# A change to a kernel

A Trainium2 kernel in raw Bass. Each change is traced through the code before it is run; then its result is given, and at the end why.

## The inputs

From the reference program:

~~~python
D_MODEL = 2048
BATCH = 1
SEQ = 256
DEPTH = 2
CHUNK = 64
N_LEFT_CHUNKS = 8
BAND = (N_LEFT_CHUNKS + 1) * CHUNK
A_HEADS = 16
A_HEAD_DIM = 64
A_WIDTH = A_HEADS * A_HEAD_DIM
MAX_REL = 128
N_REL = 2 * MAX_REL + 1
S5_WIDTH = D_MODEL // 2
S5_GROUP = 16
S5_GROUPS = S5_WIDTH // S5_GROUP
S5_STATE = 64
DT_MIN = 0.001
DT_MAX = 0.1
C_HEADS = 16
C_HEAD_DIM = 128
C_WIDTH = C_HEADS * C_HEAD_DIM
Q_BLOCK = 128
EVEN_MIX = A_WIDTH + S5_WIDTH
W_IN_EVEN = 3 * A_WIDTH + S5_WIDTH + A_WIDTH + S5_WIDTH
W_IN_ODD = 3 * C_WIDTH + C_WIDTH + C_HEADS
N_EVEN = (DEPTH + 1) // 2
N_ODD = DEPTH // 2
EPS = 1e-6
N_EVEN_2 = (DEPTH + 1) // 2
N_ODD_2 = DEPTH // 2
NORM_EPS = 1e-6
NEG_INF = -1e30
FORCE_SCORE = 1e30
TINY = 1e-30
D_A = D_MODEL
A_DK = 128
A_HEADS_2 = D_A // 128
A_DV = D_A // A_HEADS_2
A_QK = A_HEADS_2 * A_DK
A_CHUNK = 64
D_B = D_MODEL
B_HEADS = 16
B_DH = D_B // B_HEADS
B_KV = 4
B_HPG = B_HEADS // B_KV
B_KVW = B_KV * B_DH
CMP_LEN = 32
CMP_STRIDE = 16
SEL_LEN = 64
def setup_inputs(seed=0):
    out = dict(first_inputs(seed))
    for name, value in second_inputs(seed + 1).items():
        if name != "x":
            out[name + "_2"] = value
    return out
def setup_inputs(seed=0):
    import zlib
    import numpy as np
    out = dict(_drawn_inputs(seed))
    spreads = {}
    factors = {'norm_even_g': 3.808,
     's5_lambda_re': 64.0,
     's5_lambda_im': 33.88,
     's5_log_dt': 34.128,
     's5_b_re': 47.48,
     's5_b_im': 48.336,
     's5_c_re': 47.368,
     's5_c_im': 48.808,
     'w_glu': 3.265,
     'b_glu': 33.26,
     'norm_odd_g': 8.0}
    for name, (base, spread) in spreads.items():
        noise = np.random.default_rng([zlib.crc32(name.encode()), seed]).standard_normal(out[name].shape)
        drawn = base * np.exp(spread * noise) if base else spread * noise
        out[name] = __import__('jax').numpy.asarray(drawn.astype(out[name].dtype))
    for name, factor in factors.items():
        out[name] = (out[name] * factor).astype(out[name].dtype)
    return out
~~~

## The kernel

This version passes the check below. Parts that the changes do not touch are left out, as marked.

~~~python
from contextlib import ExitStack
import math
import numpy as np
import concourse.bass as bass
from concourse import mybir
F32 = mybir.dt.float32
U32 = mybir.dt.uint32
ALU = mybir.AluOpType
ACT = mybir.ActivationFunctionType
AX_X = mybir.AxisListType.X
P = 128
T = 256
D = 2048
KT = D // P
# ... lines 15 to 22 left out
HEADS = 16
# ... lines 24 to 52 left out
def columns(spec):
    out, at = {}, 0
    for name, width in spec:
        out[name] = (at, width)
        at += width
    return out, at
PARAMS, N_PARAMS = columns([
    ("g_even", KT), ("g_odd", KT), ("g_final", KT), ("g_even2", KT), ("g_odd2", KT), ("g_final2", KT),
    ("lam_re", 32), ("lam_im", 32), ("log_dt", 32), ("d_skip", PAIRS), ("b_glu", PAIRS),
    ("b_forget", 1), ("lb", HEADS), ("gain", HEADS), ("pe_k", CMP_LEN), ("pe_v", CMP_LEN),
    ("rg", RGB * 16)])
RG_COLS = dict(w=0, b=4, ba=5, bi=6, lam=7)
# ... lines 65 to 71 stand in the diff
        self.base, self.n, self.i, self.per = 0, 0, 0, 0
    def mark(self, instruction):
        instruction.then_inc(self.sem, 1)
        self.n += 1
        return instruction
    def settle(self):
        self.eng.wait_ge(self.sem, self.base + self.i * self.per + self.n)
# ... lines 79 to 83 left out
class Load:
    def __init__(self, slot, src, width, freed, others=0):
        self.slot, self.src, self.width, self.freed, self.others = slot, src, width, freed, others
class Phase:
    def __init__(self, turns, units, loads, scratch=()):
        self.turns, self.units, self.loads, self.scratch = turns, units, loads, scratch
class Fast:
    def __init__(self, ph, pairs, kh, first, one_set=False):
        self.ph, self.pairs, self.kh, self.first, self.one_set = ph, pairs, kh, first, one_set
# ... lines 93 to 96 left out
def plan(phases):
    units = 0
# ... lines 99 to 124 left out
def program(nc, a, out):
    with ExitStack() as ctx:
        def sb(name, shape, dt=F32):
            return ctx.enter_context(nc.sbuf_tensor(name, shape, dt))
        def signal(name):
            s = ctx.enter_context(nc.semaphore(name))
            signals.append(s)
            return s
        signals = []
        psum = ctx.enter_context(nc.psum_tensor("psum", [P, 8, 512], F32))
        bank = [psum[:, n, :] for n in range(8)]
# ... lines 136 to 141 left out
        def pcol(name, a0=0, width=None):
            c, w = PARAMS[name]
            return par[:, c + a0:c + a0 + (w - a0 if width is None else width)]
        def ccol(name, a0=0, width=None):
            c, w = CONSTS[name]
            return con[:, c + a0:c + a0 + (w - a0 if width is None else width)]
        ident, ones = ccol("ident"), ccol("ones")
        ssq = sb("ssq", [P, T])
        rstd = sb("rstd", [P, T])
# ... lines 151 to 167 left out
        wide_a = sb("wide_a", [P, 8, T])
# ... lines 169 to 183 left out
        def tiles(name, n):
            return lambda i: a[name][ds(i, 1), n].rearrange("a p n -> (a p) n")
        even1 = Phase(PAIRS, 6, [Load(n, tiles("w_even1", n), SLOT, n + 1) for n in range(4)] +
                      [Load(6, None, 0, 6, 2)] +
                      [Load(n, tiles("w_even1", n), SLOT, n + 1) for n in range(4, 6)])
        glu = Phase(1, 8, [Load(n, tiles("w_glu", n), SLOT, 2 * n + 2) for n in range(4)])
        def four(name, slots):
# ... lines 191 to 197 stand in the diff
        hgrn = Phase(HEADS, 14, [Load((0, 1, 2, 4)[n], tiles("w_hgrn", n), SLOT, (6, 7, 13, 14)[n]) for n in range(4)],
                     (3,))
        gates = Phase(1, 1, [Load(3, tiles("w_gates", 0), KT * 3 * HEADS + P - 3 * HEADS, 1)])
        cmp_in = Phase(GROUPS, 2, [Load((5, 6)[n], tiles("w_cmp_in", n), SLOT, n + 1) for n in range(2)])
        cmp_w1 = Phase(1, 4, [Load((4, 2, 3, 6)[n], tiles("w_cmp1", n), SLOT, n + 1) for n in range(4)] +
                       [Load(9, tiles("w_cmp2", 0), 2 * P, 4)])
        nsa = Phase(GROUPS, 42, [Load(n % 4, tiles("w_nsa", n), SLOT, 7 * (n // 2) + 6 + n % 2) for n in range(12)],
                    (5, 6))
        out3 = Phase(8, 14, four("w_out3", (0, 1, 2, 3)), (5, 6, 8, 9))
        rg = Phase(RGB, 14, [Load(n, tiles("w_rg", n), SLOT, (6, 7, 13, 14)[n]) for n in range(4)] +
                   [Load(7, tiles("w_rgg", 0), 8 * P, 11)])
        first, rest = four("w_out4", (0, 1, 2, 3)), [Load(8 + n, tiles("w_out4b", n), 8 * P, 7 * n + 7)
                                                     for n in range(2)]
        out4 = Phase(4, 14, [first[0], first[1], rest[0], first[2], first[3], rest[1]])
        phases = plan([even1, glu, out1, forget, odd1, out2, hgrn, cmp_in, gates, cmp_w1, nsa, out3,
# ... lines 213 to 216 left out
        fast_odd = Fast(odd1, tuple((2 * n, 2 * n + 1, None) for n in range(4)), 8, 8, True)
# ... lines 218 to 223 left out
        def at(slot, c0, c1):
            if slot < RING:
                return ring[:, slot, c0:c1]
            if slot == 7:
                return ring[:, 6, HALF_SLOT + c0:HALF_SLOT + c1]
            return mix_flat[:, (20, 24)[slot - 8] * T + c0:(20, 24)[slot - 8] * T + c1]
# ... lines 230 to 265 left out
        sums_odd = [sums_in(mix_flat[:, 0:4 * 8 * P], 8)[:, f] for f in range(4)]
# ... lines 267 to 276 left out
        q_two, k_two, v_two, z_two, gate_two = w2, w5, w8, w6[:, 0, :, :], w6[:, 1, :, :]
# ... lines 278 to 283 left out
        raw, raw_last = mix[:, 16:32, :], mix[:, 0:16, :]
# ... lines 285 to 287 left out
        used = ctx.enter_context(nc.semaphore("used"))
# ... lines 289 to 293 left out
        def done(ph, i, unit):
            return ph.base + i * ph.units + unit
        def wait_load(pe, ph, i, n):
            ld = ph.loads[n]
            pe.wait_ge(landed[ld.slot], ld.land0 + i * ld.land_per)
        def tile(ph, n, t):
            return at(ph.loads[n].slot, t * P, (t + 1) * P)
        squares = signal("squares")
        ssq_ready = signal("ssq_ready")
        sum_ready = signal("sum_ready")
        rms_guess = signal("rms_guess")
# ... lines 305 to 310 stand in the diff
        sq_ready = signal("sq_ready")
        x_final = signal("x_final")
        sums_made, forms_made = signal("sums_made"), signal("forms_made")
        first_read, later_read = signal("first_read"), signal("later_read")
        q_ready, k_ready, v_ready = signal("q_ready"), signal("k_ready"), signal("v_ready")
        s_ready = signal("s_ready")
# ... lines 317 to 334 left out
        f_in, f_ln, f_cum, ck_ready = (signal(n) for n in ("f_in", "f_ln", "f_cum", "ck_ready"))
        cum_made = signal("cum_made")
# ... lines 337 to 366 left out
        nc_ = sb("neg_cum", [16, T])
        fl = wide_a[0:16, 0:4, :]
# ... lines 369 to 386 left out
        def after(n):
            return n + CREDIT
# ... lines 389 to 396 left out
        def _(sp):
            def fill(ph, ld, i, first):
# ... lines 399 to 412 left out
                else:
                    back, unit = ld.free_later
                    sp.wait_ge(used, ph.base + (i + back) * ph.units + unit)
                sp.dma_start(at(ld.slot, 0, ld.width), ld.src(i)).then_inc(landed[ld.slot], 16)
# ... lines 417 to 440 left out
        def _(pe):
# ... lines 442 to 450 left out
            def values(ph, i, n, dst, units=1):
# ... lines 452 to 456 left out
                mm.then_inc(used, units)
            def norm(out_n):
                pe.wait_ge(ssq_ready, after(out_n + 1))
                pe.matmul(bank[7][:, 0:T], ones, ssq[:, :], start=True, stop=False)
                pe.wait_ge(tail_squared, after(2 * out_n + 2))
                pe.matmul(bank[7][:, 0:T], ones, sq[:, 1, :], start=False, stop=True).then_inc(sum_ready, 1)
            def norm_pair(out_n):
                pe.wait_ge(ssq_ready, after(out_n + 1))
# ... lines 465 to 477 stand in the diff
                        pe.wait_ge(squares, after(k // 4 + 1))
                    mm = pe.matmul(bank[7][:, 0:T], ones, mix[:, k, :], start=k == 0, stop=k == KT - 1)
                mm.then_inc(sum_ready, 1)
            def block_products(f, i, q, act, sums, sums_needed, late=None, banks_free=(), hooks=(), begun=0,
                               tokens_out=False, last_form=None):
# ... lines 483 to 486 left out
                def run(unit, dst, weight, tokens, new, k0=0, k1=kh):
                    for j in range(k0, k1):
                        stationary, moving = (tokens(j), weight(j)) if tokens_out else (weight(j), tokens(j))
                        mm = pe.matmul(dst, stationary, moving, start=new and j == 0,
# ... lines 491 to 504 left out
                pe.wait_ge(first_read, after(2 * g))
# ... lines 506 to 511 left out
                pe.wait_ge(later_read, after(5 * g - 1))
                run(2, second, form(0), lambda j: sums[1][:, j], True, 0, upto)
                pe.wait_ge(later_read, after(5 * g))
# ... lines 515 to 530 left out
                pe.wait_ge(later_read, after(5 * g + 1))
                run(4, second, block(2), lambda j: sums[2][:, j], False)
                pe.wait_ge(first_read, after(2 * g + 1))
# ... lines 534 to 537 left out
                pe.wait_ge(later_read, after(5 * g + 2))
                run(6, second, form(2), lambda j: act(1, j, later), False)
                pe.wait_ge(sums_made, after(sums_needed))
                pe.wait_ge(later_read, after(5 * g + 3))
# ... lines 542 to 643 left out
            unscaled(lambda k: tile(even1, 0, k), bank[0][:, 0:T], raw, 0)
# ... lines 645 to 649 left out
                if b > 3:
                    pe.wait_ge(glu_t, after(b - 3))
                if b % 2 == 0:
                    wait_load(pe, glu, 0, b // 2)
                glu_block(b, 7 if b < 3 else 0, 8)
            pe.wait_ge(o_used, after(PAIRS))
# ... lines 656 to 663 stand in the diff
                s_base = 2 * PAIRS
                def scores():
                    k_pair = fast_odd.number(i, 1)
                    pe.wait_ge(first_read, after(2 * k_pair + 2))
                    pe.wait_ge(later_read, after(5 * k_pair + 5))
                    for e in range(2):
                        causal_scores(bank[3 + e], k_two[:, e, :], q_two[:, e, :]).then_inc(s_ready, 1)
# ... lines 671 to 673 left out
                def mix_values():
                    v_pair = fast_odd.number(i, 2)
                    pe.wait_ge(o_used, after(PAIRS + i))
                    pe.wait_ge(first_read, after(2 * v_pair + 2))
                    pe.wait_ge(later_read, after(5 * v_pair + 5))
                    for e in range(2):
                        pe.wait_ge(pt_used, after(s_base + 2 * i + e + 1))
                        o = bank[7][:, e * T:(e + 1) * T]
                        pe.matmul(o, v_two[:, e, 0:P], probT[:, e, 0:T], start=True, stop=False)
# ... lines 683 to 694 stand in the diff
                block_products(fast_odd, i, 1, of_h, sums_odd, 12)
                block_products(fast_odd, i, 2, of_h, sums_odd, 12, None, (), ((3, scores),), 0, True)
                block_products(fast_odd, i, 3, of_h, sums_odd, 12, None, (),
                               ((3, lambda: turn(0)), (4, lambda: turn(1)), (6, mix_values)))
            two_heads(0, True)
            with pe.Fori(1, TWO_HEADS) as i:
# ... lines 701 to 732 left out
            def attend(j):
                v_pair = fast_h.number(j, 1)
                pe.wait_ge(att_ready, after(j + 1))
                pe.wait_ge(first_read, after(2 * v_pair + 2))
                pe.wait_ge(later_read, after(5 * v_pair + 5))
# ... lines 738 to 755 left out
            def head(i, first, second=False):
                f_pair = fast_h.number(i, 0)
                if first:
# ... lines 759 to 766 left out
                    pe.wait_ge(first_read, after(2 * f_pair + 2))
                    values(hgrn, 0, 2, bank[0])
                    pe.wait_ge(later_read, after(5 * f_pair + 5))
# ... lines 770 to 785 left out
            pe.wait_ge(first_read, after(2 * last_pair + 2))
# ... lines 787 to 789 left out
            pe.wait_ge(later_read, after(5 * last_pair + 5))
# ... lines 791 to 833 left out
            def all_read(i, q):
                g = fast_nsa.number(i, q)
                pe.wait_ge(first_read, after(2 * g + 2))
                pe.wait_ge(later_read, after(5 * g + 5))
# ... lines 838 to 885 left out
            def rg_block(i, first):
# ... lines 887 to 897 left out
                def plain(n, dst, units):
# ... lines 899 to 901 left out
                    mm.then_inc(used, units)
# ... lines 903 to 920 left out
        def _(s):
            st = Steps(s, step_sem["act"])
            def norm(n, loaded=True):
                if not loaded:
                    st.mark(s.activation(unused[:, :], ccol("ones", 0, 1), ACT.Abs_reciprocal_sqrt))
                st.settle()
                s.wait_ge(sum_ready, after(n + 1))
                s.activation(rstd[:, :], bank[7][:, 0:T], ACT.Abs_reciprocal_sqrt, bias=ccol("eps"), scale=1.0 / D)\
                    .then_inc(rms_guess, 1)
            def norm_pair():
# ... lines 931 to 933 left out
                s.activation(rstd[:, :], nv, ACT.Abs_reciprocal_sqrt).then_inc(rms_guess, 1)
                s.wait_ge(final_mean, after(1))
                s.activation(sq[:, 0, :], ssq[:, :], ACT.Abs_reciprocal_sqrt).then_inc(final_guess, 1)
            def keep_raw(block, g, dst):
                s.activation(dst, block, ACT.Copy, scale=g).then_inc(raw_ready, 1)
            def first_reads(f, i, q, dst, added=None, between=None):
                n_pair = f.number(i, q)
                s.wait_ge(used, done(f.ph, i, 7 * q + 1))
                s.wait_ge(later_read, after(5 * n_pair - 1))
                s.activation(kept, bank[f.bank(q)][:, 0:P], ACT.Copy).then_inc(first_read, 1)
                if between is not None:
                    between()
                s.wait_ge(used, done(f.ph, i, 7 * q + 5))
                if added is not None:
                    s.wait_ge(x_added, after(added))
                s.activation(dst[:, 0, 0:P], bank[f.bank(q)][:, 0:P], ACT.Copy).then_inc(first_read, 1)
            def block_reads(f, turns, first, x_before, tail=None, g=None, x_raw=None, scaled=None,
                            between=None):
# ... lines 952 to 960 left out
                def turn(n, final, between=None):
                    i = first + n
                    for q in range(2):
# ... lines 964 to 967 left out
                        if final and q:
                            for c in range(2):
# ... lines 970 to 978 left out
                                if scaled is not None:
                                    square = s.activation(sq_scaled[:, c, :], one(x, k), ACT.Square,
                                                          scale=scaled[:, k])
# ... lines 982 to 1003 left out
            s.activation(s5t[:, 0, :], pcol("log_dt"), ACT.Exp).then_inc(s5_act, 1)
            s.wait_ge(sp_in, after(1))
            st.mark(s.activation(rgt[:, 1, :], rgt[:, 0, :], ACT.Exp, scale=-1.0))
            s.activation(lbt[:, 1, :], lbt[:, 0, :], ACT.Exp).then_inc(sp_exp, 1)
            s.wait_ge(s5_mid, after(1))
            s.activation(s5[:, 0, 0:32], s5t[:, 1, :], ACT.Exp).then_inc(s5_act, 1)
# ... lines 1010 to 1019 left out
            with s.Fori(0, PAIRS) as i:
                s.wait_ge(used, done(even1, i, 1))
                s.wait_ge(first_scaled, after(1))
                s.wait_ge(y_used, after(i))
                s.activation(uT[:, :], bank[0][:, 0:T], ACT.Copy).then_inc(u_ready, 1)
                s.wait_ge(used, done(even1, i, 2))
                s.activation(qT[:, :], bank[1][:, 0:T], ACT.Copy, scale=64 ** -0.5).then_inc(q_ready, 1)
# ... lines 1027 to 1033 left out
                s.wait_ge(used, done(even1, i, 3))
                s.activation(kT[:, :], bank[0][:, 0:T], ACT.Copy).then_inc(k_ready, 1)
                s.wait_ge(used, done(even1, i, 4))
                s.activation(vN[:, :], bank[1][:, 0:T], ACT.Copy).then_inc(v_ready, 1)
# ... lines 1038 to 1041 left out
                s.wait_ge(used, done(even1, i, 5))
                s.activation(gate[:, :], bank[0][:, 0:T], ACT.Tanh, scale=0.5).then_inc(za_tanh, 1)
                for e in range(2):
                    s.wait_ge(pt_ready, after(2 * i + e + 1))
                    s.activation(probT[:, e, :], bank[HEAD_BANKS[e]][:, 0:384], ACT.Copy).then_inc(pt_used, 1)
                s.wait_ge(used, done(even1, i, 6))
                s.activation(sq[:, 0, :], bank[1][:, 0:T], ACT.Tanh, scale=0.5).then_inc(zb_tanh, 1)
                s.wait_ge(gelu_in, after(i + 1))
                s.activation(sq[:, 1, :], w4[:, 1, :], ACT.Tanh, scale=GELU_S).then_inc(gelu_t, 1)
            for b in range(8):
                s.wait_ge(used, done(glu, 0, b + 1))
                s.wait_ge(glu_mixed, after(b - 1))
                s.activation(sq[:, b % 2, :], bank[GLU_BANKS[b % 4]][:, 0:T], ACT.Tanh, bias=bgh[:, b:b + 1], scale=0.5)\
# ... lines 1055 to 1060 stand in the diff
            s.activation(fl[:, 3, :], fl[:, 2, :], ACT.Ln, bias=ccol("ones", 0, 1)[0:16, :]).then_inc(f_ln, 1)
            def two_heads(i, first):
                if not first:
                    first_reads(fast_odd, i, 0, q_two)
                first_reads(fast_odd, i, 1, k_two)
                first_reads(fast_odd, i, 2, v_two)
                for e in range(2):
                    s.wait_ge(m_ready, after(2 * PAIRS + 2 * i + e + 1))
                    exps(score[:, e, :], prob[:, e, :], [nmax[:, e, t:t + 1] for t in range(2)],
                         [psums[:, e, t:t + 1] for t in range(2)], P ** -0.5).then_inc(e_ready, 1)
                z_pair = fast_odd.number(i, 3)
                s.wait_ge(used, done(odd1, i, 22))
                s.wait_ge(later_read, after(5 * z_pair - 1))
                s.activation(kept, bank[0][:, 0:P], ACT.Copy).then_inc(first_read, 1)
                for e in range(2):
                    s.wait_ge(pt_ready, after(2 * PAIRS + 2 * i + e + 1))
                    s.activation(probT[:, e, :], bank[5 + e][:, 0:384], ACT.Copy).then_inc(pt_used, 1)
                s.wait_ge(used, done(odd1, i, 26))
                s.activation(z_two[:, 0, 0:P], bank[0][:, 0:P], ACT.Copy).then_inc(first_read, 1)
                s.wait_ge(first_read, after(2 * z_pair + 2))
                s.wait_ge(later_read, after(5 * z_pair + 5))
                s.activation(gate_two, z_two, ACT.Tanh, scale=0.5).then_inc(z_tanh, 1)
# ... lines 1083 to 1086 left out
            block_reads(fast2, 4, 0, 8, 1, g_both, raw_last, pcol("g_final"))
            norm_pair()
            def gate_of(j):
                g_pair = fast_h.number(j, 1)
                s.wait_ge(first_read, after(2 * g_pair + 2))
                s.wait_ge(later_read, after(5 * g_pair + 5))
                s.wait_ge(hq_used, after(j + 1))
                s.activation(gate[:, :], value_gate[:, 1, :], ACT.Tanh, scale=0.5).then_inc(hg_tanh, 1)
            def mixed(j):
                s.wait_ge(ht_ready, after(j + 1))
                s.activation(mix[:, ds(j, 1), :].rearrange("p a t -> p (a t)"), bank[4][:, 0:T], ACT.Copy,
                             scale=lbt[:, 3, ds(j, 1)]).then_inc(h_mixed, 1)
# ... lines 1099 to 1123 left out
            def guess_of():
                st.settle()
                s.activation(stat[:, 2, :, 0], stat[:, 1, :, 0], ACT.Exp, scale=-0.5).then_inc(ho_guess, 1)
            def forget_exp(i):
                s.wait_ge(hf_in, after(i + 1))
                s.activation(w2[:, 1, :], w2[:, 0, :], ACT.Exp, scale=-1.0).then_inc(hf_exp, 1)
            def query_gate(i):
                s.wait_ge(later_read, after(5 * fast_h.number(i, 0) + 5))
                s.wait_ge(hg_used, after(i))
                s.activation(gate[:, :], fq[:, 1, :], ACT.Tanh, scale=0.5).then_inc(hq_tanh, 1)
            def forget_logs(i):
                s.wait_ge(hf_split, after(i + 1))
                st.mark(s.activation(w8[:, 0, :], w4[:, 0, :], ACT.Ln))
                s.activation(w8[:, 1, :], w4[:, 1, :], ACT.Ln, scale=1.0 / SPLIT).then_inc(hf_ln, 1)
# ... lines 1138 to 1142 left out
            def decays_high(i):
                s.wait_ge(span_ready, after(12 * i + 12))
                s.activation(wide_b[:, 4:8, :], wide_a[:, 4:8, :], ACT.Exp).then_inc(decay_ready, 1)
            def first_head():
# ... lines 1147 to 1150 left out
                s.wait_ge(used, done(hgrn, 0, 8))
                s.activation(value_gate[:, 0, :], bank[0][:, 0:T], ACT.Copy).then_inc(first_read, 2)
                decays_low(0)
                s.wait_ge(used, done(hgrn, 0, 14))
                s.activation(value_gate[:, 1, :], bank[1][:, 0:T], ACT.Copy).then_inc(later_read, 5)
# ... lines 1156 to 1158 left out
            def head(i, second):
# ... lines 1160 to 1167 left out
                def between():
# ... lines 1169 to 1188 left out
            def keep_inputs(i):
                for n in range(2):
                    s.wait_ge(used, done(cmp_in, i, n + 1))
                    s.activation(wide_b[:, ds(i + 4 * n, 1), :].rearrange("p a t -> p (a t)"), bank[n][:, 0:T],
                                 ACT.Copy).then_inc(ckv_ready, 1)
# ... lines 1194 to 1197 left out
            s.wait_ge(used, done(gates, 0, 1))
# ... lines 1199 to 1201 left out
            for n in range(2):
                s.wait_ge(used, done(cmp_w1, 0, 2 * n + 2))
# ... lines 1204 to 1206 left out
            def keep_turned(i, e):
# ... lines 1208 to 1210 left out
                for b in range(2):
                    s.activation(probT[:, b, :], bank[5 + b][:, 0:384], ACT.Copy).then_inc(pt_used, 1)
# ... lines 1213 to 1221 left out
            def gates_of(i, q, heads):
                g = fast_nsa.number(i, q)
                s.wait_ge(first_read, after(2 * g + 2))
                s.wait_ge(later_read, after(5 * g + 5))
                for e in heads:
                    s.wait_ge(z_used, after(g_base + 4 * i + e - 1))
                    s.activation(head_gate[e % 2][:, :], zs[e // 2][:, e % 2, :], ACT.Tanh, scale=0.5).then_inc(z_tanh, 1)
            def keep_compressed():
                s.wait_ge(c_out, after(1))
                s.activation(Kc[:, :], bank[4][:, 0:GROUPS * NCMP], ACT.Copy).then_inc(c_kept, 1)
# ... lines 1232 to 1254 left out
            def root(i):
                s.wait_ge(rg_v, after(i + 1))
                s.activation(w6[:, 0, :, :], w3[:, :, :], ACT.Sqrt, scale=0.25).then_inc(rg_s, 1)
            def rg_block(i, first):
# ... lines 1259 to 1262 left out
                if not first:
                    first_reads(fast_rg, i, 0, xpad[:, :, 4:T + 4], None, lambda: root(i - 1))
                    s.wait_ge(used, done(rg, i, 8))
                    s.wait_ge(later_read, after(5 * z_pair - 1))
                    s.activation(kept, bank[3][:, 0:P], ACT.Copy).then_inc(first_read, 1)
# ... lines 1268 to 1274 left out
                s.activation(w5[:, :, :], w5[:, :, :], ACT.Exp, scale=-1.0).then_inc(rg_log, 1)
                s.wait_ge(rg_mixed, after(i))
                if not first:
                    s.wait_ge(used, done(rg, i, 12))
                    s.activation(z_rg[:, 0, 0:P], bank[3][:, 0:P], ACT.Copy).then_inc(first_read, 1)
# ... lines 1280 to 1286 left out
                s.wait_ge(first_read, after(2 * z_pair + 2))
                s.wait_ge(later_read, after(5 * z_pair + 5))
                s.activation(z_gate, z_rg, ACT.Tanh, scale=0.5).then_inc(rgg_tanh, 1)
# ... lines 1290 to 1297 left out
        def _(g):
# ... lines 1299 to 1302 left out
            with g.Fori(0, PAIRS) as i:
                for t in range(4):
# ... lines 1305 to 1307 left out
                    g.tensor_tensor(states5(t, 1), w9[:, 0, :], w8[:, 1, :], ALU.subtract).then_inc(state_ready, 1)
            g.wait_ge(con_in, 16)
            g.wait_ge(cum_made, after(1))
            g.dma_start(cum_row, nc_[:, :]).then_inc(cum_out, 16)
            g.wait_ge(cum_out, 16)
            rows = cum_row.rearrange("(e n) t -> n e t", e=2)
            g.dma_start(cum_two, rows[0:1].to_broadcast([P, 2, T])).then_inc(cum_in, 16)
# ... lines 1315 to 1323 left out
            with g.Fori(0, TWO_HEADS - 1) as i:
                masks(i)
                g.wait_ge(ck_ready, after(4 * i + 4))
                g.dma_start(cum_two, rows[ds(i + 1, 1)].to_broadcast([P, 2, T])).then_inc(cum_in, 16)
            masks(TWO_HEADS - 1)
            def high_spans(i):
# ... lines 1330 to 1338 left out
                g.tensor_tensor(dv[:, :, 0, :], last, bv[:, :, 0, :], ALU.subtract).then_inc(span_ready, 1)
# ... lines 1340 to 1390 left out
        def _(v):
            st = Steps(v, step_sem["dve"])
            def then(instruction):
                st.mark(instruction)
                st.settle()
# ... lines 1396 to 1413 left out
            def scale(x_raw, first=None):
                for k, n in ((0, 1), (1, 1), (2, 2), (4, 2), (6, 2), (8, 4), (12, 4)):
                    v.tensor_tensor(h[:, k:k + n, :], x_raw[:, k:k + n, :],
                                    rstd[:, :].unsqueeze(1).to_broadcast([P, n, T]), ALU.mult).then_inc(h_ready, n)
                    if k == 6 and first is not None:
                        v.wait_ge(used, done(first, 0, 1))
                        v.tensor_tensor(bank[0][:, 0:T], bank[0][:, 0:T], rstd[:, :], ALU.mult)\
                            .then_inc(first_scaled, 1)
            def sums(dst, lo, hi, before, only=range(4)):
                at_ = lambda x, n: x[:, :, n * P:(n + 1) * P]
                for n in only:
                    if n == 0:
                        ins = v.tensor_tensor(dst[0], at_(lo, 1), at_(hi, 1), ALU.add)
                    elif n == 1:
                        v.wait_ge(sums_made, after(before + 1))
                        ins = v.tensor_tensor(dst[1], dst[0], at_(lo, 0), ALU.subtract)
                    elif n == 2:
                        ins = v.tensor_tensor(dst[2], at_(lo, 1), at_(lo, 0), ALU.subtract)
                    else:
                        v.wait_ge(sums_made, after(before + 2))
                        ins = v.tensor_tensor(dst[3], at_(hi, 0), dst[1], ALU.subtract)
                    ins.then_inc(sums_made, 1)
            def three_forms(f, i, q, first=False):
# ... lines 1437 to 1439 left out
                if not first:
                    v.wait_ge(used, done(f.ph, i, 7 * q - 4))
# ... lines 1442 to 1454 left out
            def fourth_form(f, i, q, first=False):
# ... lines 1456 to 1459 left out
                if not first:
                    v.wait_ge(used, done(f.ph, i, 7 * q - 1))
# ... lines 1462 to 1470 left out
            def first_sum(f, i, q):
                g = f.number(i, q)
                v.wait_ge(used, done(f.ph, i, 7 * q + 2))
                v.wait_ge(first_read, after(2 * g + 1))
                v.wait_ge(later_read, after(5 * g))
                v.tensor_tensor(part_b, bank[f.bank(q) + 1][:, 0:P], kept, ALU.add).then_inc(later_read, 1)
            def two_sums(f, i, q, dst):
                g = f.number(i, q)
                second, third = (bank[f.bank(q) + n][:, 0:P] for n in (1, 2))
                v.wait_ge(used, done(f.ph, i, 7 * q + 4))
                v.tensor_tensor(part_c, second, kept, ALU.add).then_inc(later_read, 1)
                v.wait_ge(later_read, after(5 * g + 2))
                v.tensor_tensor(dst[:, 1, P:T], third, part_c, ALU.add).then_inc(later_read, 1)
            def three_sums(f, i, q, dst):
                first_sum(f, i, q)
                two_sums(f, i, q, dst)
            def fourth_sum(f, i, q, dst):
                v.wait_ge(used, done(f.ph, i, 7 * q + 6))
                v.tensor_tensor(dst[:, 0, P:T], bank[f.bank(q) + 1][:, 0:P], kept, ALU.add).then_inc(later_read, 1)
            def fifth_sum(f, i, q, dst):
                v.wait_ge(used, done(f.ph, i, 7 * q + 7))
                v.tensor_tensor(dst[:, 1, 0:P], bank[f.bank(q) + 2][:, 0:P], part_b, ALU.add).then_inc(later_read, 1)
            def combine(f, i, q, more, block, tail, between=None, scaled=False, final=False, early=None):
# ... lines 1494 to 1514 left out
                if final:
                    v.wait_ge(first_read, after(2 * g + 2))
                    v.wait_ge(later_read, after(5 * g + 4))
# ... lines 1518 to 1524 left out
                    v.wait_ge(later_read, after(5 * g + 5))
# ... lines 1526 to 1533 left out
                v.wait_ge(first_read, after(2 * g + 2))
                v.wait_ge(later_read, after(5 * g + 5))
# ... lines 1536 to 1579 left out
            v.tensor_tensor(g_both[:, :], pcol("g_final"), pcol("g_even2"), ALU.mult).then_inc(g_made, 1)
# ... lines 1581 to 1583 left out
            v.tensor_tensor(lbt[:, 0, :], pcol("lb"), pcol("lb"), ALU.subtract).then_inc(sp_in, 1)
# ... lines 1585 to 1616 left out
            for k in range(KT):
                if k % 4 == 0:
                    v.wait_ge(x_in[k // 4], 16)
                v.tensor_scalar(raw[:, k, :], x[:, k, :], pcol("g_even", k, 1), None, ALU.mult).then_inc(raw_ready, 1)
# ... lines 1621 to 1653 left out
            with v.Fori(0, PAIRS) as i:
# ... lines 1655 to 1695 left out
                for e in range(2):
                    bias = ring[:, 6, 512 + e * T:768 + e * T]
# ... lines 1698 to 1728 left out
                st.settle()
# ... lines 1730 to 1734 left out
            for b in range(8):
# ... lines 1736 to 1741 left out
                    fourth_form(fast1, 0, 0, True)
                if b % 4 == 3:
                    v.wait_ge(used, glu.base)
                    v.wait_ge(glu_mixed, after(b + 1))
                    sums([m[:, b - 3:b + 1, :] for m in sums1], mix[:, b - 3:b + 1, :], mix[:, b + 5:b + 9, :], b - 3)
            add_out(fast1, 4, 0, 0)
# ... lines 1748 to 1771 stand in the diff
                    three_sums(fast_odd, i, 0, q_two)
                    three_forms(fast_odd, i, 1)
# ... lines 1774 to 1781 stand in the diff
                three_sums(fast_odd, i, 2, v_two)
                v.wait_ge(ck_ready, after(4 * i + 4))
                for e in range(2):
                    v.wait_ge(s_ready, after(base + e + 1))
                    apart(v)
                    masked_max(bank[3 + e], forget_mask[:, e, :], score[:, e, :],
                               [stat[:, 0, t, e:e + 1] for t in range(2)])
                    st.settle()
                    v.tensor_scalar(nmax[:, e, :], stat[:, 0, :, e], -P ** -0.5, None, ALU.mult).then_inc(m_ready, 1)
                three_forms(fast_odd, i, 3)
                fourth_sum(fast_odd, i, 2, v_two)
# ... lines 1793 to 1796 left out
                fifth_sum(fast_odd, i, 2, v_two)
                fourth_form(fast_odd, i, 3)
                three_sums(fast_odd, i, 3, z_two)
# ... lines 1800 to 1828 left out
            def from_raw(ph, unit, dst, src, sem, times):
                v.wait_ge(used, done(ph, 0, unit))
                v.tensor_tensor(dst, src[:, 0:T], rstd[:, :], ALU.mult).then_inc(sem, times)
            def forget_in(i, raw=False):
                f_pair = fast_h.number(i, 0)
                v.wait_ge(first_read, after(2 * f_pair + 2))
                if not raw:
                    v.wait_ge(later_read, after(5 * f_pair + 4))
# ... lines 1837 to 1852 left out
                v.tensor_tensor_scan(w5[:, 1, :], ccol("chunk"), w5[:, 0, :], 0.0, ALU.mult, ALU.add)\
# ... lines 1854 to 1911 left out
            def two_forms(i, q, first=False):
# ... lines 1913 to 1916 left out
                else:
                    v.wait_ge(used, done(hgrn, i, 7 * q - 4))
# ... lines 1919 to 1921 left out
                v.tensor_tensor(t2, b22, t1, ALU.subtract).then_inc(forms_made, 2)
            def new_block():
                (b11, b21, b12, b22), _ = pieces(fast_h, 0)[0]
                v.tensor_tensor(b12, b12, b22, ALU.subtract).then_inc(block_made, 1)
            def last_form(i):
                v.wait_ge(used, done(hgrn, i, 6))
                (b11, b21, b12, b22), (t2, t1, t4) = pieces(fast_h, 1)[0]
                v.tensor_tensor(t4, b21, t2, ALU.subtract).then_inc(last_form_made, 1)
            def value_block(i):
                (b11, b21, b12, b22), _ = pieces(fast_h, 1)[0]
                v.wait_ge(forms_made, after(2 * fast_h.number(i, 1) + 2))
                v.tensor_tensor(b12, b12, b22, ALU.subtract).then_inc(value_block_made, 1)
            def first_pair_last(i):
                v.wait_ge(forms_made, after(2 * fast_h.number(i, 0) + 2))
                v.wait_ge(used, done(hgrn, i, -1))
                (b11, b21, b12, b22), (t2, t1, t4) = pieces(fast_h, 0)[0]
                v.tensor_tensor(t4, b21, t2, ALU.subtract).then_inc(first_pair_form, 1)
# ... lines 1939 to 2021 left out
            v.tensor_tensor(t2, b22, t1, ALU.subtract).then_inc(forms_made, 1)
            for n in range(2):
# ... lines 2024 to 2027 left out
                if n == 0:
                    then(v.tensor_tensor(b12, b12, b22, ALU.subtract))
                    v.wait_ge(used, done(cmp_w1, 0, 1))
# ... lines 2031 to 2127 left out
            def convolve(i):
                x_pair = fast_rg.number(i, 0)
                v.wait_ge(first_read, after(2 * x_pair + 2))
                v.wait_ge(later_read, after(5 * x_pair + 5))
# ... lines 2132 to 2223 left out
def shape_constants():
    c = np.zeros((P, N_CONSTS), np.float32)
    def put(name, value):
        at, width = CONSTS[name]
        c[:, at:at + width] = value
    put("half_pi", math.pi / 2)
    put("ident", np.eye(P))
    put("ones", 1.0)
    q = np.arange(P)[:, None]
    far = np.concatenate([q - np.arange(P)[None, :], P + q - np.arange(T)[None, :]], 1)
    put("alibi", np.where(far >= 0, -far, FAR))
    put("causal", np.where(far >= 0, 0.0, NEG))
    last = CMP_STRIDE * np.arange(NCMP)[None, :] + CMP_LEN - 1
    far = np.concatenate([q - last, P + q - last], 1)
    put("alibi_c", np.where(far >= 0, -far, np.where(far[:, [0, NCMP]].repeat(NCMP, 1) >= 0, FAR, 0.0)))
    put("seen_c", far >= 0)
    put("slopes", 2.0 ** (-8.0 * np.arange(1, HEADS + 1) / HEADS))
    put("time", np.arange(T))
    key, query = np.arange(P)[:, None] % TB, np.arange(TB)[None, :]
    levels = []
    for lv in range(NEAR - 1):
        m = 1 << lv
        levels.append((key // (2 * m) == query // (2 * m)) & (key // m % 2 == 0) & (query // m % 2 == 1))
    levels.append(key == query)
# ... lines 2248 to 2253 stand in the diff
        return np.reshape(v, (width, P)).T
    def cut(w, first, width=P):
        b = w[:, first:first + width]
        return b.reshape(-1, P, width).transpose(1, 0, 2).reshape(P, -1)
    def series(w, firsts):
        return np.stack([np.stack([cut(w, f) for f in turn]) for turn in firsts])
    def packed(w, blocks, ktiles, turns):
        b = np.stack([cut(w, P * n) for n in range(blocks)])
        b = b.reshape(turns, blocks // turns, P, ktiles, P).transpose(0, 1, 3, 2, 4)
        b = b.reshape(turns, -1, TILES, P, P).transpose(0, 1, 3, 2, 4)
        return np.ascontiguousarray(b.reshape(turns, -1, P, TILES * P))
    par = np.zeros((P, N_PARAMS), np.float32)
    def put(name, value):
        at, width = PARAMS[name]
        par[:, at:at + width] = value
    put("g_even", col(i["norm_even_g"][0], KT))
    put("g_odd", col(i["norm_odd_g"][0], KT))
    put("g_final", col(i["final_norm_g"], KT))
    put("g_even2", col(i["norm_w_2"][0], KT))
# ... lines 2273 to 2291 left out
    bc = np.zeros((PAIRS, P, 4, P), np.float32)
# ... lines 2293 to 2302 left out
    halves = i["odd_w_out_2"][0].reshape(RGB, 2, P, D).transpose(1, 0, 2, 3)
    most, rest = (halves[:, s].reshape(-1, D) for s in (slice(0, 8), slice(8, RGB)))
    we, wo, w2 = i["w_in_even"][0], i["w_in_odd"][0], i["even_w_in_2"][0]
    out = dict(
        xT=np.ascontiguousarray(i["x"][0].T).reshape(KT, P, T), params=par, consts=shape_constants(),
        rel=np.ascontiguousarray(rel), s5_bc=bc.reshape(PAIRS, P, 4 * P),
        w_even1=series(we, [[3072 + P * n, P * n, 1024 + P * n, 2048 + P * n, 4096 + P * n, 5120 + P * n]
# ... lines 2310 to 2316 stand in the diff
        w_hgrn=series(w2, [[2048 + P * n, P * n, 4096 + P * n, 6144 + P * n] for n in range(HEADS)]),
        w_gates=np.pad(cut(w2, 13312, 48), ((0, 0), (0, P - 48)))[None, None],
        w_cmp_in=series(w2, [[10240 + P * n, 10752 + P * n] for n in range(GROUPS)]),
        w_cmp1=np.stack([i[f"cmp_w1_{c}_2"][0].reshape(2, TILES, P, P)[half].transpose(1, 0, 2).reshape(P, -1)
                         for c in "kv" for half in range(2)])[None],
        w_cmp2=np.concatenate([i["cmp_w2_k_2"][0], i["cmp_w2_v_2"][0]], 1)[None, None],
# ... lines 2323 to 2325 left out
        w_out3=np.concatenate([blocks(half) for half in i["even_w_out_2"][0].reshape(2, D, D)]),
        w_rg=series(i["odd_w_in_2"][0], [[256 * n, 256 * n + P, 2560 + 256 * n, 2560 + 256 * n + P]
                                         for n in range(RGB)]),
        w_rgg=np.stack([i["rg_w_a_2"][0], i["rg_w_i_2"][0]], 1)
        .reshape(RGB, 2, 2, P, 2, P).transpose(0, 3, 1, 4, 2, 5).reshape(RGB, 1, P, 8 * P),
        w_out4=blocks(most),
        w_out4b=blocks(rest).reshape(4, 2, 2, P, 4 * P).transpose(0, 1, 3, 2, 4).reshape(4, 2, P, 8 * P),
    )
    return {k: np.ascontiguousarray(v) for k, v in out.items()}
# ... lines 2335 to 2344 left out
~~~

## The check

Each version is built for the chip and then run in the instruction-level simulator with its race detector on. The run must end, and the outputs must be finite and agree with the reference within bounds. A version can fail by a data race, a semaphore race, a deadlock, NaN or inf, wrong values, a read of memory that it has not written, or a refusal by the build. The simulator fills memory that was never written with NaN and refuses most reads of bytes that still belong to an earlier tile. The race detector takes semaphore waits and drains, with what follows from them, as order. Queue order serves between TensorE's matmuls and transposes, except in the row-tile case below; on another engine it does not order a compute instruction's write after an earlier compute instruction's read, whatever the distance. It also counts as data races, when nothing orders them, two engines on one PSUM bank and 32-partition quadrant, reads included; two matmuls from different row tiles of one tiling mode into one bank and quadrant; and two Pool instructions in which different Q7 cores both read or both write the same 16 partitions, the cores being counted from each operand's start partition. A wait on an engine's compute instruction covers its earlier compute instructions. Most reads of SBUF or PSUM bytes last written under another tensor's name are refused, padding included.

## Change 1, to the kernel above

~~~diff
--- before.py
+++ after.py
@@ -65,7 +65,7 @@
 CONSTS, N_CONSTS = columns([
     ("half_pi", 1), ("eps", 1), ("ident", P), ("ones", P), ("alibi", 384), ("causal", 384), ("alibi_c", 2 * NCMP),
     ("seen_c", 2 * NCMP), ("slopes", HEADS), ("time", T), ("level", NEAR * TB),
-    ("chunk", T)])
+    ("chunk", T), ("pick", HEADS)])
 class Steps:
     def __init__(self, eng, sem):
         self.eng, self.sem = eng, sem
@@ -191,7 +191,7 @@
             return [Load(slots[n], tiles(name, n), SLOT, (6, 7, 13, 14)[n]) for n in range(4)]
         pairs4 = ((0, 1, None), (2, 3, None))
         out1 = Phase(4, 14, four("w_out1", (0, 1, 2, 3)), (5, 6))
-        forget = Phase(1, 1, [Load(7, tiles("w_forget", 0), KT * HEADS, 1)])
+        forget = Phase(1, 0, [Load(7, tiles("w_forget", 0), KT * 2 * HEADS, 7)])
         odd1 = Phase(TWO_HEADS, 28, [Load(n % 4, tiles("w_odd1", n), SLOT, 7 * (n // 2) + 6 + n % 2) for n in range(8)],
                      (5, 6))
         out2 = Phase(4, 14, four("w_out2", (0, 1, 2, 3)), (5, 6))
@@ -305,6 +305,7 @@
         raw_ready, first_scaled = signal("raw_ready"), signal("first_scaled")
         tail_added, tail_squared = signal("tail_added"), signal("tail_squared")
         g_made = signal("g_made")
+        f_parts, f_kept, f_sum = signal("f_parts"), signal("f_kept"), signal("f_sum")
         pair_mean, final_mean, final_guess = signal("pair_mean"), signal("final_mean"), signal("final_guess")
         h_ready = signal("h_ready")
         x_added = signal("x_added")
@@ -465,13 +466,13 @@
                 pe.matmul(bank[7][:, 0:T], ones, ssq[:, :], start=True, stop=True)
                 pe.matmul(bank[7][:, T:2 * T], ones, square_sum[:, 0, :], start=True, stop=True)\
                     .then_inc(sum_ready, 1)
-            def unscaled(stationary, dst, x_raw, raw_from, between=None, place=4):
+            def unscaled(stationary, dst, x_raw, raw_from, between=None, place=4, units=1):
                 for k in range(KT):
                     pe.wait_ge(raw_ready, after(raw_from + k + 1))
                     mm = pe.matmul(dst, stationary(k), x_raw[:, k, :], start=k == 0, stop=k == KT - 1)
                     if between is not None and k == place:
                         between()
-                mm.then_inc(used, 1)
+                mm.then_inc(used, units)
             def norm_of_squares():
                 for k in range(KT):
                     if k % 4 == 0:
@@ -656,8 +657,15 @@
             pe.wait_ge(glu_t, after(5))
             out_proj(fast1, 4, 0, range(8), range(8, 16), sums1, 8, (4, glu_mixed, after(8), 4, 1),
                      ((glu_t, after(7)),))
+            wait_load(pe, odd1, 0, 0)
+            unscaled(lambda k: tile(odd1, 0, k), bank[3][:, 0:T], raw, KT, lambda: norm(0), 4, 6)
             wait_load(pe, forget, 0, 0)
-            unscaled(lambda k: at(7, k * HEADS, (k + 1) * HEADS), bank[6][0:HEADS, 0:T], raw, KT, lambda: norm(0))
+            for k in range(KT):
+                t = k % 4
+                mm = pe.matmul(bank[6][32 * t:32 * t + 32, 0:T], at(7, 2 * k * HEADS, 2 * (k + 1) * HEADS), raw[:, k, :],
+                               start=k < 4, stop=k >= KT - 4)
+                if k >= KT - 4:
+                    mm.then_inc(f_parts, 1)
             def of_h(half, j, cols):
                 return h[:, 8 * half + j, cols]
             def two_heads(i, first):
@@ -683,12 +691,13 @@
                         mm = pe.matmul(o[:, P:T], v_two[:, e, P:T], probT[:, e, T:T + P], start=False, stop=True)
                     mm.then_inc(o_ready, 1)
                 if first:
-                    for e in range(2):
-                        wait_load(pe, odd1, 0, e)
-                        for k in range(KT):
-                            mm = pe.matmul(bank[3 + e][:, 0:T], tile(odd1, e, k), raw[:, k, :], start=k == 0,
-                                           stop=k == KT - 1)
-                        mm.then_inc(used, 1 if e else 6)
+                    wait_load(pe, odd1, 0, 1)
+                    for k in range(KT):
+                        mm = pe.matmul(bank[4][:, 0:T], tile(odd1, 1, k), raw[:, k, :], start=k == 0, stop=k == KT - 1)
+                    mm.then_inc(used, 1)
+                    pe.wait_ge(f_kept, after(1))
+                    pe.matmul(bank[6][0:HEADS, T:2 * T], ccol("pick"), wide_a[:, 4, :], start=True, stop=True)\
+                        .then_inc(f_sum, 1)
                     pe.wait_ge(h_ready, after(2 * KT))
                 else:
                     block_products(fast_odd, i, 0, of_h, sums_odd, 12)
@@ -1055,6 +1064,8 @@
                     .then_inc(glu_t, 1)
             block_reads(fast1, 4, 0, 0, 0, pcol("g_odd"), raw)
             norm(1)
+            s.wait_ge(f_parts, after(4))
+            s.activation(wide_a[:, 4, :], bank[6][:, 0:T], ACT.Copy).then_inc(f_kept, 1)
             s.wait_ge(f_in, after(1))
             st.mark(s.activation(fl[:, 2, :], fl[:, 1, :], ACT.Exp, scale=-1.0))
             st.settle()
@@ -1748,24 +1759,27 @@
             rms(1)
             scale(raw)
             v.wait_ge(h_ready, after(2 * KT))
-            sums(sums_odd, h[:, 0:8, :], h[:, 8:16, :], 8)
-            v.wait_ge(used, done(forget, 0, 1))
-            then(v.tensor_tensor(fl[:, 0, :], bank[6][0:HEADS, 0:T], rstd[0:HEADS, :], ALU.mult))
-            then(v.tensor_scalar(fl[:, 0, :], fl[:, 0, :], pcol("b_forget")[0:16, :], None, ALU.add))
-            v.scalar_tensor_tensor(fl[:, 1, :], fl[:, 0, :], -1.0, fl[:, 0, :], ALU.mult, ALU.max).then_inc(f_in, 1)
+            sums(sums_odd, h[:, 0:8, :], h[:, 8:16, :], 8, range(2))
             v.sem_inc(forms_made, 2)
             three_forms(fast_odd, 0, 1)
+            sums(sums_odd, h[:, 0:8, :], h[:, 8:16, :], 8, range(2, 4))
             for e in range(2):
                 v.wait_ge(used, done(odd1, 0, 6 + e))
                 copied = v.tensor_tensor(q_two[:, e, :], bank[3 + e][:, 0:T], rstd[:, :], ALU.mult)
                 copied.then_inc(later_read if e else first_read, 5 if e else 2)
+            first_sum(fast_odd, 0, 1)
             fourth_form(fast_odd, 0, 1)
-            v.wait_ge(f_ln, after(1))
-            then(v.tensor_scalar(fl[:, 1, :], fl[:, 0, :], 0.0, None, ALU.min))
-            then(v.tensor_tensor(fl[:, 2, :], fl[:, 3, :], fl[:, 1, :], ALU.subtract))
-            then(v.tensor_scalar(fl[:, 2, :], fl[:, 2, :], P ** 0.5, None, ALU.mult))
-            v.tensor_tensor_scan(nc_[:, :], ccol("ones", 0, 1)[0:16, :].to_broadcast([16, T]), fl[:, 2, :], 0.0,
-                                 ALU.mult, ALU.add).then_inc(cum_made, 1)
+            v.wait_ge(f_sum, after(1))
+            then(v.tensor_tensor(fl[:, 0, :], bank[6][0:HEADS, T:2 * T], rstd[0:HEADS, :], ALU.mult))
+            then(v.tensor_scalar(fl[:, 0, :], fl[:, 0, :], pcol("b_forget")[0:16, :], None, ALU.add))
+            v.scalar_tensor_tensor(fl[:, 1, :], fl[:, 0, :], -1.0, fl[:, 0, :], ALU.mult, ALU.max).then_inc(f_in, 1)
+            def forget_sums():
+                v.wait_ge(f_ln, after(1))
+                then(v.tensor_scalar(fl[:, 1, :], fl[:, 0, :], 0.0, None, ALU.min))
+                then(v.tensor_tensor(fl[:, 2, :], fl[:, 3, :], fl[:, 1, :], ALU.subtract))
+                then(v.tensor_scalar(fl[:, 2, :], fl[:, 2, :], P ** 0.5, None, ALU.mult))
+                v.tensor_tensor_scan(nc_[:, :], ccol("ones", 0, 1)[0:16, :].to_broadcast([16, T]), fl[:, 2, :], 0.0,
+                                     ALU.mult, ALU.add).then_inc(cum_made, 1)
             def two_heads(i, first, last):
                 base = 2 * PAIRS + 2 * i
                 if not first:
@@ -1774,8 +1788,12 @@
                     fourth_sum(fast_odd, i, 0, q_two)
                     fifth_sum(fast_odd, i, 0, q_two)
                     fourth_form(fast_odd, i, 1)
-                three_sums(fast_odd, i, 1, k_two)
+                if not first:
+                    first_sum(fast_odd, i, 1)
+                two_sums(fast_odd, i, 1, k_two)
                 three_forms(fast_odd, i, 2)
+                if first:
+                    forget_sums()
                 fourth_sum(fast_odd, i, 1, k_two)
                 fifth_sum(fast_odd, i, 1, k_two)
                 fourth_form(fast_odd, i, 2)
@@ -2248,6 +2266,7 @@
     put("level", np.concatenate(levels, 1))
     put("chunk", np.arange(T) % CHUNK != 0)
     put("eps", EPS)
+    put("pick", np.tile(np.eye(2 * HEADS)[:, 0:HEADS], (4, 1)))
     return c
 def lay_out(i):
     def col(v, width):
@@ -2310,7 +2329,8 @@
                             for n in range(PAIRS)]),
         w_glu=packed(i["w_glu"][0], 8, 8, 1),
         w_out1=blocks(i["w_out_even"][0]),
-        w_forget=cut(wo, 8192, HEADS)[None, None],
+        w_forget=np.pad(cut(wo, 8192, HEADS).reshape(P, KT, HEADS), ((0, 0), (0, 0), (0, HEADS)))
+        .reshape(1, 1, P, -1),
         w_odd1=series(wo, [[D * m + P * (n + TWO_HEADS * e) for m in range(4) for e in range(2)]
                            for n in range(TWO_HEADS)]),
         w_out2=blocks(i["w_out_odd"][0]),
~~~

### Trace

1. The diff, hunk by hunk.
 - CONSTS gains `pick`, 16 columns.
 - `forget` becomes `Phase(1, 0, ...)`, load width 16*32 = 512, freed at unit 7, slot 7.
 - Semaphores `f_parts`, `f_kept`, `f_sum` are added.
 - `unscaled` gains `units`.
 - PE: odd1 tile 0 goes to bank 3 before the forget products, which become four 32-row outputs in bank 6, columns 0:256.
 - PE in `two_heads(0)`: only tile 1 remains (bank 4), then the `pick` product goes to bank 6, rows 0:16, columns 256:512.
 - ACT: bank 6 is copied to `wide_a[:, 4, :]`.
 - DVE: sums are split, `first_sum(fast_odd, 0, 1)` is hoisted, the forget chain moves after `fourth_form`, and the scan sits in `forget_sums`.
 - DVE `two_heads`: `three_sums` of q=1 is split.
 - Host: `pick` data, and `w_forget` padded to 32 columns per k-tile.

2. Host shapes. `cut(wo, 8192, HEADS)` is [128, 256], reshaped to [128, 16, 16] and padded to [128, 16, 32], then to [1, 1, 128, 512]. The load width KT*2*HEADS is 512. The PE slice for k=15 is 480:512. `pick` is eye(32)[:, 0:16] tiled four times, [128, 16]. Row 32t+j selects head j, so the product sums four partial rows. The padded rows 16..31 of each group are zeros, not unwritten. These shapes agree.

3. Column tiles. For k=0..3, `start` is true and t=0..3, so each quadrant of bank 6 has its bits cleared once. k=4 returns to t=0 and accumulates. By the Trainium skill's PSUM page, the zero region is bank by quadrant, so the four groups do not clear one another. All have K=128 from partition 0, so they share the row placement and differ only in column tile. k=12..15 raise `f_parts` to 4. ACT waits for 4 and reads all 128 written partitions. The quadrants close cleanly.

4. The `pick` product. PE waits `f_kept` 1 before writing bank 6, so the ACT read of that bank is over. The start clears bits in quadrant 0 of bank 6 only, after the partial sums have been copied. `wide_a[:, 4, :]` is separate from `fl`, which is `wide_a[0:16, 0:4, :]`. DVE waits `f_sum` 1 before reading columns 256:512. The operands are fp32 and legal.

5. The `used` count. `forget` adds 0 units, so odd1 starts at the same base. Tile 0 adds 6, the forget products add none, and tile 1 adds 1, making 7. The slot 7 load is freed at 7, a PE instruction later than the forget products. DVE waits for 6 and 7 before its two `q_two` copies. The count agrees.

6. Does bank 3 still hold unread results of out1 when tile 0 starts? Before the change, the forget products went through `raw_ready` up to 32 before bank 3 was touched. Now k=0 waits only for 17. `z_pair` in rg shows bank 3 for q=1, and out1 has q=0 and q=1. ACT reads the unit-5 result of that bank and raises `first_read` to 2g+2. The waits printed inside `block_products` reach 2g+1 and 5g+3. A possible race stands here, but `bank()`, `keep_raw`'s place in the turn and several PE lines are left out, so it remains unproven.

7. The hoisted `first_sum`. The pair number is `fast_odd.number(0, 1)`. With `first` 8 and four pairs a turn, that is 9. Its waits are:
 - `used >= done(odd1, 0, 9)`,
 - `first_read >= after(19)`,
 - `later_read >= after(45)`.
 After eight out1 pairs, `first_read` is 16 and `later_read` is 40. The `q_two` copies add 2 and 5, giving 18 and 45. The third wait is met.

8. Who raises `first_read` from 18 to 19? Only `first_reads(fast_odd, 0, 1, k_two)` on ACT, at `s.activation(kept, ...).then_inc(first_read, 1)`. It is the first call in ACT's `two_heads` for the first turn. The preceding ACT lines are contiguous in the diff hunk and the next printed lines:
 - `norm(1)`,
 - wait `f_parts` 4 and copy, raising `f_kept`,
 - `s.wait_ge(f_in, after(1))`,
 - Exp, settle, Ln raising `f_ln`,
 - the definition of `two_heads`.
 So ACT must pass `f_in` 1 before it can reach the `kept` read.

9. Who raises `f_in`? Only the DVE `scalar_tensor_tensor(fl[:, 1, :], ...)`. Its new position is after `first_sum(fast_odd, 0, 1)`, `fourth_form(fast_odd, 0, 1)` and the `f_sum` wait. Before the change it stood ahead of `three_forms`, and the first wait on `first_read` 19 came later inside `three_sums`.

10. Could PE or a credit break this? PE can reach the `pick` product, since `f_kept` precedes ACT's `f_in` wait. It can then run odd1 unit 8 into bank 0, with the forms ready and two sums made. That satisfies `used`, as far as unit 9 goes, but raises no `first_read`. `after(n)` adds one fixed CREDIT to every count, so 19 stays one above 18. The cycle is DVE waiting on `first_read` 19, ACT waiting on `f_in` 1, and DVE holding the instruction that raises `f_in`. Both engines process their own streams in order, so no schedule escapes it.

11. Remaining changes. Sums 2 and 3 are issued before the first q=1 sum, with `before` counts unchanged. `two_sums` raises `later_read` by 2 after `first_sum`'s 1, which keeps five per pair. `forget_sums` waits `f_ln`, behind the same `f_in`. `cum_made` moves later, with no other fault visible.

12. Weighing. The bank 3 overlap in step 6 comes earlier in time but rests on lines left out. The cycle in steps 8 to 10 is certain on every schedule. The forecast is that ACT and DVE wait on each other before the first head pair is finished, with a race on bank 3 as the less certain alternative.

Verdict before the run: it deadlocks (chance of passing: 3 in 100).

### Result

The version failed with a data race.

~~~text
PsumBankConflict: PSUM bank conflict (core 0): PE WRITE(psum) and the earlier Activation READ(psum) both use PSUM bank 3, partitions 0-31, and nothing orders them: the earlier instruction is Activation instruction #177 and engine PE is only synchronized with Activation instructions through #176.
Prior Instruction I-7214 : ACT Activation wait:S[x_added]>=19 out=[dt.float32@w3_set:[[512, 128], [1, 128]]] in=[dt.float32@psum_set+1536:[[4096, 128], [1, 128]], 0, 1, 0] func=ActivationFunctionType.Copy  update:S[first_read]++1
Current Instruction I-1640 :  PE Matmult wait:S[raw_ready]>=29 out=[dt.float32@psum_set+1536:[[4096, 128], [1, 256]]] in=[dt.float32@mix_set+4096:[[8192, 128], [1, 256]], dt.float32@ring_set:[[14336, 128], [1, 128]]] start_tensor_calc=True stop_tensor_calc=False tile_size=(128, 128) tile_position=(0, 0) 
~~~

## Trying a fix

Step 6. PE's `raw_ready`>=29 is `after(17)`, so CREDIT is 12; Activation #177's `x_added`>=19 is `after(7)`, pair 7, whose read raises `first_read` to 16. PE must wait for it. Steps 8 to 10 leave a deadlock, so ACT's `kept` read must precede its `f_in` wait.

~~~diff
--- before.py
+++ after.py
@@ -659,4 +659,5 @@
                      ((glu_t, after(7)),))
             wait_load(pe, odd1, 0, 0)
+            pe.wait_ge(first_read, after(16))
             unscaled(lambda k: tile(odd1, 0, k), bank[3][:, 0:T], raw, KT, lambda: norm(0), 4, 6)
             wait_load(pe, forget, 0, 0)
@@ -1067,12 +1068,13 @@
             s.wait_ge(f_parts, after(4))
             s.activation(wide_a[:, 4, :], bank[6][:, 0:T], ACT.Copy).then_inc(f_kept, 1)
-            s.wait_ge(f_in, after(1))
-            st.mark(s.activation(fl[:, 2, :], fl[:, 1, :], ACT.Exp, scale=-1.0))
-            st.settle()
-            s.activation(fl[:, 3, :], fl[:, 2, :], ACT.Ln, bias=ccol("ones", 0, 1)[0:16, :]).then_inc(f_ln, 1)
+            def forget_terms():
+                s.wait_ge(f_in, after(1))
+                st.mark(s.activation(fl[:, 2, :], fl[:, 1, :], ACT.Exp, scale=-1.0))
+                st.settle()
+                s.activation(fl[:, 3, :], fl[:, 2, :], ACT.Ln, bias=ccol("ones", 0, 1)[0:16, :]).then_inc(f_ln, 1)
             def two_heads(i, first):
                 if not first:
                     first_reads(fast_odd, i, 0, q_two)
-                first_reads(fast_odd, i, 1, k_two)
+                first_reads(fast_odd, i, 1, k_two, None, forget_terms if first else None)
                 first_reads(fast_odd, i, 2, v_two)
                 for e in range(2):
~~~

The wait for 16 puts tile 0 after pair 7's last ACT read of bank 3. DVE's later increment follows it through `used`. The `between` hook lets ACT raise `first_read` to 19, which frees `first_sum`, then `f_in`, then `f_ln` before `forget_sums`. The risks are a left-out use of `wide_a[:, 4, :]`, a form that unit 9 needs from `fourth_form`, and the left-out place where ACT calls `two_heads`. Chance of passing: 77 in 100.

The patched version passed the check.

The run confirms that the two edits together pass; the patched version was not run on a chip. The wait for 16 cures the bank 3 race and gives up only tile 0's start before out1's last ACT read of bank 3. That pair 7 makes the sixteenth count is inferred, since the lines that number the pairs are left out. The move of `f_in` into `between` keeps the hoisted `first_sum`; no run tested it alone or showed the deadlock. ACT's unit-5 copy for `k_two` now stands behind `f_in`.

## Why change 1 failed

The rule is in the message and in the Trainium skill's PSUM page: two engines on one bank and quadrant need order. Before the change, the forget products on bank 6 waited for `raw_ready` counts 17 to 32, all 16 of out1's raw blocks, before bank 3 was touched. The last of these presumably follow the pair's reads, though the place of `keep_raw` in the turn is left out. The reordering removed that cover.

A chip is exposed to a collision error and to losing the unread product; not run.

The trace in hindsight. Step 6 reached the place, noting "Now k=0 waits only for 17" and the read that raises `first_read` to 2g+2, then left it "unproven". Step 12 ranked it below the cycle although it "comes earlier in time". What the printed code offered was the old order: a whole `unscaled` on bank 6, through `raw_ready` 32, stood before bank 3. The printed waits of `block_products` reach only `first_read` 2g+1, and rg reads its q=1 result from `bank[3]`. The definition of `bank()` is left out, so this was a strong inference.

The cycle of steps 8 to 10 holds on the printed lines, with the pair numbered as step 7 takes it, though no run showed it: it would stop the kernel only later than the bank 3 write. The patched version does not have it, since `forget_terms` runs in `between`, after the Copy that gives 19.

Step 6 also tested bank 3 alone. Bank 4 kept its cover, because tile 1 follows tile 0's waits through `raw_ready` 32 on the PE queue.

To carry over. When a matmul group is moved ahead of another on the PE queue, list the waits the other group made for it, and check that the first matmul into a reused PSUM bank and quadrant is still ordered, by its own wait or an earlier one on the queue, after the last access to them by another engine. Where a data race and a cycle of waits are found, a race whose instruction runs before the cycle stops the kernel is met first.
